# A change to a kernel

A Trainium2 kernel in raw Bass. Each change is traced through the code before it is run; then its result is given, and at the end why.

## The inputs

From the reference program:

~~~python
D_MODEL = 2048
BATCH = 1
SEQ = 256
DEPTH = 1
DEC_BATCH = 8
DEC_SEQ = 1
PAST_LEN = 2048
PAGE_SIZE = 128
F32 = jnp.float32
HEAD_DIM = 128
RET_HEADS = D_MODEL // (2 * HEAD_DIM)
NSA_HEADS = D_MODEL // (2 * HEAD_DIM)
NSA_KV_HEADS = 2
RET_W = RET_HEADS * HEAD_DIM
NSA_W = NSA_HEADS * HEAD_DIM
KV_W = NSA_KV_HEADS * HEAD_DIM
MIX_W = RET_W + NSA_W
RET_CHUNK = 128
RET_ROPE_THETA = 10000.0
ROPE_THETA = 500000.0
ROT_DIM = HEAD_DIM // 4
CMP_BLOCK = 64
SEL_TOPK = 16
WINDOW = 512
WIN_Q_BLOCK = 128
SEL_Q_BLOCK = 64
N_GROUPS = 4
EXPERTS_PER_GROUP = 8
N_EXPERTS = N_GROUPS * EXPERTS_PER_GROUP
EXPERT_TOPK = 2
D_EXPERT = 512
MOE_BLOCK = 128
LN_EPS = 1e-5
GN_EPS = 1e-5
NEG = -1e30
DEEPNORM_ALPHA = (2 * DEPTH) ** 0.25
DEEPNORM_BETA = (8 * DEPTH) ** -0.25
SPLITS = (RET_W, RET_W, RET_W, RET_W, NSA_W, KV_W, KV_W, KV_W, KV_W, KV_W, KV_W, NSA_HEADS * 3)
IN_W = sum(SPLITS)
kernel_name = 'retnet_nsa_hymba_hmoe_deepnorm_step'
~~~

The reference program's inputs, by name, type and shape:

~~~text
x_prompt: float32 [1, 256, 2048]
x_sample: float32 [8, 1, 2048]
cache_cmp_k: float32 [1, 160, 128, 2, 128]
cache_cmp_v: float32 [1, 160, 128, 2, 128]
cache_sel_k: float32 [1, 160, 128, 2, 128]
cache_sel_v: float32 [1, 160, 128, 2, 128]
cache_win_k: float32 [1, 8, 512, 2, 128]
cache_win_v: float32 [1, 8, 512, 2, 128]
state_ret: float32 [1, 8, 8, 128, 128]
page_table: int32 [8, 16]
w_in: float32 [1, 2048, 6680]
w_cmp_k: float32 [1, 64, 128]
w_cmp_v: float32 [1, 64, 128]
ret_gn_g: float32 [1, 1024]
w_o: float32 [1, 2048, 2048]
ln1_g: float32 [1, 2048]
ln1_b: float32 [1, 2048]
w_group: float32 [1, 2048, 4]
b_group: float32 [1, 4]
w_expert: float32 [1, 2048, 32]
b_expert: float32 [1, 32]
w_gate: float32 [1, 32, 2048, 512]
w_up: float32 [1, 32, 2048, 512]
w_down: float32 [1, 32, 512, 2048]
ln2_g: float32 [1, 2048]
ln2_b: float32 [1, 2048]
~~~

## The kernel

This version passes the check below. Parts that the changes do not touch are left out, as marked.

~~~python
from contextlib import ExitStack
import numpy as np
import concourse.bass as bass
from concourse import mybir
F32 = mybir.dt.float32
I32 = mybir.dt.int32
ALU = mybir.AluOpType
F32R = mybir.dt.float32r
ACT = mybir.ActivationFunctionType
AX_X = mybir.AxisListType.X
P = 128
D = 2048
KT = D // P
NP_TOK, NS_TOK = 256, 8
T = NP_TOK + NS_TOK
TOK = ((0, 128), (128, 128), (256, 8))
DH = 128
H = 8
KV = 2
# ... lines 20 to 24 left out
CHUNK = 512
PAST, PAGE, CB = 2048, 128, 64
NPAGE = PAST // PAGE
NBLK = PAST // CB
WIN = 512
TOPK = 16
NG, EPG, NE, DE = 4, 8, 32, 512
BS = 32
# ... lines 33 to 55 left out
def _layout(parts):
    at, places = 0, {}
# ... lines 58 to 64 left out
def constants():
    p = np.arange(P)
    log_g = np.log1p(-np.exp2(-5.0 - np.arange(H, dtype=np.float64)))
    rel = p[None, :] - p[:, None]
    dmask = np.concatenate([np.where(rel >= 0, np.exp(np.maximum(rel, 0) * g), 0.0) for g in log_g], 1)
# ... lines 70 to 102 left out
    row = np.arange(64)
# ... lines 104 to 107 left out
    to_half = np.concatenate([((np.arange(16)[:, None] == ((4 * h + r32 // 8) * 2 + r32 // G % 2)[None]) * 1.0) for h in (0, 1)], 1)
    mine = np.where(np.arange(32)[:, None] // 8 == np.arange(4)[None], 0.0, NEG)
    sample = [
        ("own", eye8), ("own_add", (eye8 - 1.0) * -NEG),
# ... lines 112 to 118 stand in the diff
class Counter:
    def __init__(self, eng, sem):
        self.eng, self.sem, self.base, self.k, self.i, self.per = eng, sem, 0, 0, None, 0
# ... lines 122 to 128 left out
    def link(self, ins):
        ins.then_inc(self.sem, 1)
        self.k += 1
        self.eng.wait_ge(self.sem, self.value())
class Memory:
    pass
def view(base, first, *dims):
    v = base[:, first:first + int(np.prod(dims))]
    if len(dims) == 1:
        return v
    names = "abcd"[:len(dims)]
    return v.rearrange(f"p ({' '.join(names)}) -> p {' '.join(names)}", **dict(zip(names, dims)))
class Taker:
    def __init__(self, base, first, end):
        self.base, self.at, self.end = base, first, end
    def __call__(self, *dims):
        v = view(self.base, self.at, *dims)
        self.at += int(np.prod(dims))
        assert self.at <= self.end, (self.at, self.end)
        return v
# ... lines 149 to 154 left out
END = XT0 + KT * T
T_WIDE = 2 * P + BS
KEEP = 1000 + T_WIDE - T
SLOT = 4 * CHUNK
NSLOT = 17
# ... lines 160 to 164 left out
GROUP_COLS = KV_COLS + tuple(NQ + 2 * DH * r for r in range(4)) + tuple(
    c + 2 * DH * r for r in range(4) for c in (RQ, RK, RV, RG))
N_TILES = 2 * len(GROUP_COLS)
Q_TILE, R_TILE = 12, 20
FRONT_SLOTS = 3
G_Q, G_RQ, G_RK, G_KV5, G_KVW, G_RV, G_RG = range(7)
N_WIN = 6
PLACE = tuple((2 + s) % NSLOT for s in range(NSLOT))
# ... lines 173 to 179 stand in the diff
    c_ = lambda n, r=P: cst[0:r, CP[n][0]:CP[n][0] + CP[n][1]]
    ident = c_("ident")
    take = Taker(arena, 0, KVC)
    ring = take(FRONT_SLOTS, KT, 2 * DH)
# ... lines 184 to 207 left out
    s_t, rows = m.s_t, m.rows
    names = (
        "consts_in gl_in wrep_in gn_in tile_done a_free v_free k_copied k_roped k_tok tok_in kv_out v_copied "
# ... lines 211 to 219 stand in the diff
    kv5 = s_t[:, G_KV5].rearrange("p (s x) -> p x s", x=8)
    kvw = s_t[:, G_KVW, 0:32].rearrange("p (s x) -> p x s", x=4)
# ... lines 222 to 228 stand in the diff
    def _(sp):
        for pair, col in enumerate(GROUP_COLS):
            if pair >= FRONT_SLOTS:
# ... lines 232 to 241 stand in the diff
        window_in(sp, a, m, 1)
        sp.wait_ge(S["wsl_free"], N_UNITS // 2 - 1)
        window_in(sp, a, m, 4)
    @block.gpsimd
    def _(pool):
        pool.memset(zero, 0.0).then_inc(S["zero_ready"], 1)
        pool.memset(w_gl, 0.0).then_inc(S["zero_ready"], 1)
        for g in (0, 1):
            src = a["page_table"][4 * g:4 * g + 4, :].rearrange("s n -> (s n)").unsqueeze(1).unsqueeze(2)
            pool.dma_start(page_of[:, g:g + 1], src.broadcast_to([64, 2, 1])).then_inc(S["rows_in"], 16)
# ... lines 252 to 257 stand in the diff
                for s in range(NS_TOK):
# ... lines 259 to 264 stand in the diff
                pool.dma_start(wsl[:, u // 2 % 2], a[("w_cmp_k", "w_cmp_v")[kind]][rows8 * 8:rows8 * 8 + 8, :]
                               .unsqueeze(0).broadcast_to([P, 8, DH])).then_inc(wsl_in[u // 2 % 2], 16)
            if u >= 2:
                pool.wait_ge(S["gath_free"], u - 1)
            at = (g * 4 + rows8 // 2) * 2 + rows8 % 2
            pool.indirect_dma_start(
                out=gath[:, g].rearrange("p a b -> p (a b)"), out_offset=None,
# ... lines 272 to 288 stand in the diff
        act.dma_start(gl_packed, a["w_gl"]).then_inc(S["gl_in"], 16)
        for t in (0, 1):
            act.dma_start(wrep[t * CB:(t + 1) * CB, 0, :], a["w_cmp_k"]).then_inc(S["wrep_in"], 16)
            act.dma_start(wrep[t * CB:(t + 1) * CB, 1, :], a["w_cmp_v"]).then_inc(S["wrep_in"], 16)
        def tok_out(p):
            act.wait_ge(S["k_tok"], p + 1)
            A.copy(tok[:, p], ps[:, 2 + p % 2, :].rearrange("p (t c) -> p t c", t=2)).then_inc(S["tok_in"], 1)
# ... lines 296 to 298 left out
            act.dma_start(dst[:, 2:4, :] if "_w" in name else dst, tok[:, p]).then_inc(S["kv_out"], 16)
        def take_tile(n):
            act.wait_ge(S["tile_done"], n + 1)
            bank = ps[:, n % 2, 0:T]
# ... lines 303 to 338 left out
        def retained(h):
            act.wait_ge(S["r_tr"], h + 1)
            u = h % 2
            A.copy(v_tok[:, u], ps[:, 2 + u, 0:256].rearrange("p (t d) -> p t d", t=2))
            A.activation(k_dec[:, u], ps[:, 2 + u, 256:512].rearrange("p (t d) -> p t d", t=2), ACT.Copy,
                         scale=c_("k_dec")[:, h:h + 1]).then_inc(S["r_kv"], 1)
        for n in range(N_TILES + 3):
# ... lines 346 to 390 left out
            if Q_TILE + 3 <= n < R_TILE + 3:
                i = n - Q_TILE - 3
                act.wait_ge(S["n_o"], i + 1)
                A.copy(ft[:, H + i, 0:NP_TOK], ps[:, 7, 0:NP_TOK]).then_inc(S["n_out"], 1)
            if n >= R_TILE + 6:
                r, j = (n - R_TILE) // 8, (n - R_TILE) % 8
                if j in (6, 7):
                    h = 2 * r + j - 6
# ... lines 399 to 406 stand in the diff
        done = m.dve = Counter(v, m.dve_done)
        causal = c_("causal")
        sin_n, cos_n = c_("sin_n", 32), c_("cos_n", 32)
        def rope_low(xt, n, keep):
            v.wait_ge(S["a_free"], n + 1)
# ... lines 412 to 416 left out
        def rope_full(n):
# ... lines 418 to 421 left out
            v.wait_ge(S["tile_done"], n + 1)
            bank = ps[:, n % 2, 0:T]
# ... lines 424 to 443 left out
        def shares(i):
            u, kv, g = i % 2, i // G, i % G
            v.wait_ge(S["n_exp"], i + 1)
            if i == 0:
                v.wait_ge(S["gates_in"], 1)
            v.tensor_tensor(probc[:, u], probc[:, u], c_("cmp_ok").rearrange("p (t k) -> p t k", t=2), ALU.mult)
            done.link(v.reciprocal(rc[:, u], sm[:, u]))
            gate0 = g * 3 + kv * 12
            v.tensor_tensor(rc[:, u, :, 0:2], rc[:, u, :, 0:2], gates[:, :, gate0 + 1:gate0 + 3], ALU.mult)
            done.link(v.tensor_tensor(rc[:, u, :, 2:3], rc[:, u, :, 2:3], gates[:, :, gate0:gate0 + 1], ALU.mult))
            v.tensor_tensor(probc[:, u], probc[:, u], rc[:, u, :, 2:3].broadcast_to([P, 2, 4]), ALU.mult)
            v.tensor_tensor(prob0[:, u], prob0[:, u], rc[:, u, 0, 0:2].unsqueeze(2).broadcast_to([P, 2, P]), ALU.mult)
            done.link(v.tensor_tensor(prob1[:, u], prob1[:, u], rc[:, u, 1, 0:2].unsqueeze(2).broadcast_to([P, 2, 256]), ALU.mult))
            v.sem_inc(S["n_prob"], 1)
# ... lines 458 to 466 left out
        def normed(h):
            u = h % 2
            v.wait_ge(S["r_o"], h + 1)
            bank = ps[:, 4 + u]
# ... lines 471 to 504 left out
            v.sem_inc(S["gath_free"], 1)
            if g:
                v.sem_inc(S["wsl_free"], 1)
# ... lines 508 to 513 left out
        v.tensor_scalar(by_eight[:, :, 1], gather_row, 2, 1, ALU.mult, ALU.add).then_inc(S["rows_ready"], 1)
# ... lines 515 to 517 left out
        pooled = 0
        for n in range(N_TILES + 3):
# ... lines 520 to 523 left out
                v.tensor_tensor(m.seq_row, m.seq_row, eighth, ALU.add).then_inc(S["seq_ready"], 1)
# ... lines 525 to 564 left out
            units = 1 if 3 <= n < 3 + N_FRONT_UNITS or R_TILE < n < N_TILES - 1 and j not in (5, 6) else 0
# ... lines 566 to 570 left out
        v.sem_inc(S["pooled"], 1)
    @block.tensor
    def _(pe):
        def half(n, part):
# ... lines 575 to 585 stand in the diff
                                 start=(k == 0), stop=(k == KT - 1))
            return last
        def to_rows(n, src):
# ... lines 589 to 591 left out
            for t in (0, 1):
                at = t * 256 + kv * P
# ... lines 594 to 596 left out
        def scores(i):
            kv = i // G
            q = q_t[:, i % 3]
            pe.wait_ge(S["n_roped"], i + 1)
            if i:
                pe.wait_ge(S["n_max"], i)
            else:
                pe.wait_ge(S["tok_in"], 6)
                pe.wait_ge(S["c4_in"], 1)
            pe.matmul(ps[:, 2, :], q[:, P:256], kt[:, :, kv, 0:256], start=True, stop=True)
            pe.matmul(ps[:, 3, 0:256], q[:, 0:P], kt[:, :, kv, 0:P], start=True, stop=True)
            for t in (0, 1):
                last = pe.matmul(ps[:, 3, 256 + 4 * t:260 + 4 * t], q[:, t * P:(t + 1) * P], kc4[:, kv, :], start=True, stop=True)
            last.then_inc(S["n_s"], 1)
# ... lines 611 to 687 left out
        def fold_logits():
# ... lines 689 to 691 left out
            pe.matmul(ps[0:NS_TOK, 5, 64:64 + NGL], gl_sb[:, 256:T], c_("fold"), start=True, stop=True).then_inc(S["gl_fold"], 1)
        def compress():
# ... lines 694 to 697 left out
                              c_("blk2"), start=True, stop=True)
            for t in (0, 1):
# ... lines 700 to 716 stand in the diff
            if 2 <= n <= 7:
                p, kv = (n - 2) // 2, n % 2
                pe.wait_ge(S["k_roped"], n - 1)
                to_rows(n - 2, kt[:, p, kv] if p < 2 else ck_t[:, kv])
            if 7 <= n <= 12:
                pe.wait_ge(S["a_free"], n)
# ... lines 723 to 734 left out
            if late and j == 7:
                turn_out(2 * r)
# ... lines 737 to 745 stand in the diff
            if Q_TILE + 1 <= n < R_TILE + 1:
                scores(n - Q_TILE - 1)
# ... lines 748 to 753 left out
def pages_in(pool, a, m, i):
    name, b = (("sel_k", i) if i < NS_TOK else ("sel_v", i - NS_TOK))
    pool.indirect_dma_start(out=m.pages[i % 4].rearrange("p a b -> p (a b)"), out_offset=None, in_=a[name],
                            in_offset=bass.IndirectOffsetOnAxis(ap=m.seq_row[:, b:b + 1], axis=0)).then_inc(m.page_full[i % 4], 16)
# ... lines 758 to 760 left out
def phase_s(nc, block, a, o, m, sem):
    arena, ps, xt, ident, tr = m.arena, m.ps, m.xt, m.cst[:, 0:P], m.s_t
    (_, CP), (_, CS), _ = constants()
    s_ = lambda n, r=P: m.ct[0:r, CS[n][0]:CS[n][0] + CS[n][1]]
    pages, windows = m.pages, m.windows
# ... lines 766 to 780 stand in the diff
    mx, nm, sums, rc = (w(2, 2) for _ in range(4))
    m32 = w(32)
# ... lines 783 to 789 left out
    pt_w, pt_n, pt_c = view(pt0, 1024, 2, P), view(pt0, 1280, 2, 2, 32), view(pt0, 1408, 2, 64)
    flat = outs.rearrange("p a b -> p (a b)")
    cmpt, kct, imp8 = view(flat, 0, NBLK + 1, NBLK + 1), view(flat, 0, KV, KV * P), view(flat, 1620, 256)
# ... lines 793 to 812 stand in the diff
        state_in(2)
        sp.wait_ge(front["gath_free"], N_UNITS)
        sp.wait_ge(front["wsl_free"], N_UNITS // 2)
        for b in (2, 3, 5):
# ... lines 817 to 866 stand in the diff
        pool.wait_ge(S["s_cpout"], 96)
    @block.scalar
    def _(act):
        A = nc.scalar
# ... lines 871 to 874 left out
        def turned_probs(h):
            act.wait_ge(S["s_pt"], h + 1)
            A.copy(pt[:, h], ps[:, h, :].rearrange("p (j r) -> p j r", j=4)).then_inc(S["s_pt_a"], 1)
        def keep_out(q):
            act.wait_ge(S["s_vst"], 2 * q + 2)
            A.copy(outs[:, 2 * q:2 * q + 2, :], ps[:, 4 + q, :].rearrange("p (b d) -> p b d", b=2)).then_inc(S["s_out_a"], 1)
        for i in range(2 * NS_TOK):
            if i >= 2:
                act.wait_ge(S["s_scored"], i - 1)
            for c in range(5):
# ... lines 885 to 893 stand in the diff
            if i == 11:
# ... lines 895 to 900 left out
        act.wait_ge(S["s_var"], 1)
        A.activation(std[0:64, :], agg[0:64, 1:2], ACT.Sqrt, bias=m.cst[0:64, CP["eps"][0]:CP["eps"][0] + 1]).then_inc(S["s_std"], 1)
        keep_out(2)
        act.wait_ge(S["s_ft"], 1)
        A.copy(xt[:, 0:H, NP_TOK:T], ps[:, 2, 256:320].rearrange("p (s h) -> p h s", h=H)).then_inc(S["s_ftin"], 1)
        act.wait_ge(S["s_ot"], 1)
        A.copy(xt[:, H:2 * H, NP_TOK:T], ps[:, 0, 0:64].rearrange("p (s h) -> p h s", h=H)).then_inc(S["s_fin"], 1)
        act.wait_ge(S["s_fin"], 1)
        act.wait_ge(S["s_ftin"], 1)
# ... lines 910 to 927 stand in the diff
                                   SCALE, sel[:, h].unsqueeze(1).broadcast_to([P, 4, P]), ALU.mult, ALU.add)
# ... lines 929 to 931 left out
            v.tensor_reduce(mx[:, h, 1:2], probw[:, h, :], AX_X, ALU.max).then_inc(S["s_peak"], 1)
# ... lines 933 to 940 left out
        def shares(h):
            v.wait_ge(S["s_tot"], h + 1)
            done.link(v.reciprocal(rc[:, h, :], ps[:, 3, 408:410]))
            done.link(v.tensor_tensor(rc[:, h, :], rc[:, h, :], gate2[:, h, 1:3], ALU.mult))
            v.tensor_scalar(prob[:, h, :], prob[:, h, :], rc[:, h, 0:1], None, ALU.mult)
            v.tensor_scalar(probw[:, h, :], probw[:, h, :], rc[:, h, 1:2], None, ALU.mult).then_inc(S["s_prob"], 1)
        def turned_probs(h):
            v.wait_ge(S["s_pt"], h + 1)
            v.tensor_copy(pt_w[:, h, :], ps[:, 3, 0:P])
            v.tensor_copy(pt_n[0:4, h].rearrange("p a r -> p (a r)"), ps[0:4, 3, 128:192])
            v.tensor_copy(pt_c[:, h, :], ps[:, 3, 192:256]).then_inc(S["s_pt_v"], 1)
# ... lines 952 to 954 left out
        v.wait_ge(front["r_ft"], H)
# ... lines 956 to 958 left out
        for kv in range(KV):
            v.tensor_copy(q_kv[:, kv].rearrange("p (s k g) -> p s k g", s=NS_TOK, k=KV)[:, :, kv, :], qs[:, :, kv, :])
        for h in (0, 1):
            for kv in range(KV):
# ... lines 963 to 976 stand in the diff
        done.link(v.scalar_tensor_tensor(pc, ps[0:64, 3, 0:256].rearrange("p (s b) -> p s b", s=NS_TOK), SCALE,
                                         own_add.broadcast_to([64, 8, NBLK]), ALU.mult, ALU.add))
        done.link(v.tensor_reduce(cm[0:64], prob_c[0:64, :], AX_X, ALU.max))
        v.tensor_scalar(cn[0:64], cm[0:64], -1.0, None, ALU.mult).then_inc(S["s_cmax"], 1)
# ... lines 981 to 986 stand in the diff
        done.link(v.tensor_tensor(pc, pc, own.broadcast_to([64, 8, NBLK]), ALU.mult))
        v.tensor_scalar(prob_c[0:64, :], prob_c[0:64, :], crc[0:64], None, ALU.mult).then_inc(S["s_cprob"], 1)
        state(1)
        v.wait_ge(S["s_imp"], 1)
        v.wait_ge(S["s_in"], N_IN)
        v.wait_ge(front["ret_out"], 16)
# ... lines 993 to 1001 left out
        done.link(v.tensor_tensor(eqt[0:16], eqt[0:16], s_("earlier", 16).rearrange("p (a b) -> p a b", a=NBLK + 1), ALU.mult))
# ... lines 1003 to 1009 stand in the diff
            last = v.tensor_scalar(sel[:, h].rearrange("p (b r) -> p b r", r=4),
                                   ps[:, 3, 336 + 33 * h:368 + 33 * h].unsqueeze(2).broadcast_to([P, NBLK, 4]), 1.0, -NEG, ALU.subtract, ALU.mult)
        done.link(last)
        peaks(0)
# ... lines 1014 to 1028 stand in the diff
        v.wait_ge(S["s_or"], 1)
        done.link(v.bn_stats(stats[0:64, :], ps[0:64, 2, 0:DH]))
        v.bn_aggr(agg[0:64, :], stats[0:64, :]).then_inc(S["s_var"], 1)
        v.wait_ge(S["s_std"], 1)
        done.link(v.reciprocal(std[0:64, :], std[0:64, :]))
        done.link(v.tensor_scalar(o_n[0:64, :], ps[0:64, 2, 0:DH], agg[0:64, 0:1], std[0:64, :], ALU.subtract, ALU.mult))
        v.tensor_tensor(o_n[0:64, :], o_n[0:64, :], rgn[0:64, :], ALU.mult).then_inc(S["s_gated"], 1)
        keep_out(3)
    @block.tensor
    def _(pe):
# ... lines 1039 to 1055 left out
        def scores(i):
            b, kv = i // 2, i % 2
            h = b // 4
            first, final = b % 4 == 0 and kv == 0, b % 4 == 3 and kv == 1
            pe.wait_ge(S["s_keys"], 5 * i + 5)
            for c in range(4):
                pe.matmul(ps[32 * c:32 * c + 32, h, :], own_q(b, kv), keys_t[:, i % 2, c], start=first, stop=final)
            for j in range(4):
                last = pe.matmul(ps[32 * j:32 * j + 32, 2 + 2 * h, 0:P], own_q(b, kv), keys_t[:, i % 2, 4, j * P:(j + 1) * P],
                                 start=first, stop=final)
            last.then_inc(S["s_scored"], 1)
# ... lines 1067 to 1083 left out
        def values(b):
            h, u, i = b // 4, b % 4, NS_TOK + b
            cols = slice((b % 2) * 256, (b % 2) * 256 + 256)
            if b == 0:
                pe.wait_ge(S["s_keys"], 10 * NS_TOK)
# ... lines 1089 to 1094 left out
                for c in range(4):
                    pe.matmul(out[c], pt[:, h, j, 32 * c:32 * c + 32], pages[u][:, 4 * c + j, :], start=(j == 0), stop=False)
# ... lines 1097 to 1103 stand in the diff
            for b in (2 * q, 2 * q + 1):
                for kv in range(KV):
                    at = 8 * b + 4 * kv
# ... lines 1107 to 1127 stand in the diff
                sk = tr[:, G_KV5, :].rearrange("p (s x) -> p x s", x=8)
                wk = tr[:, G_KVW, 0:32].rearrange("p (s x) -> p x s", x=4)
                for kv in range(KV):
                    pe.matmul(ps[0:64, 3, 0:256], q_kv[:, kv, :], kct[:, kv, :], start=(kv == 0), stop=(kv == 1))
                for h in (0, 1):
                    for br, new in ((0, [sk[:, 4 + kv, 4 * h:4 * h + 4] for kv in range(KV)]), (1, [wk[:, kv, 4 * h:4 * h + 4] for kv in range(KV)])):
                        at = 256 + 8 * h + 4 * br
# ... lines 1135 to 1142 stand in the diff
            if i == 8:
                pe.wait_ge(S["s_rank"], 1)
# ... lines 1145 to 1151 left out
                turn_back(0)
            if i == 12:
# ... lines 1154 to 1159 stand in the diff
        values(1)
        totals(1)
        values(2)
        turn_probs(1)
# ... lines 1164 to 1172 stand in the diff
        pe.transpose(ps[:, 2, 256:320], o_n[0:64, :], id64).then_inc(S["s_ft"], 1)
        values(7)
        fold(2)
        fold(3).then_inc(S["s_ot"], 1)
def project_in(sp, a, m, n):
    slot = PLACE[n]
    sp.dma_start(view(m.arena, slot * SLOT, KT, P), a["w_o"].rearrange("(k p) n -> p k n", p=P)[:, :, n * P:(n + 1) * P]
                 ).then_inc(m.full[slot], 16)
def phase_m(nc, a, o, m, sem):
    arena, ps, xt = m.arena, m.ps, m.xt
    _, _, (cr, CR) = constants()
    r_ = lambda n, r=P: m.cr[0:r, CR[n][0]:CR[n][0] + CR[n][1]]
    ident = r_("ident")
    ring = view(arena, 0, NSLOT, SLOT)
# ... lines 1187 to 1210 left out
    keys, above, wide, place = sm(NE), sm(NE), sm(NE), sm(NE)
# ... lines 1212 to 1222 left out
    at_block, in_block, prod = view(ye, 1536, 3, NE), view(ye, 1632, 3, NE), view(ye, 1728, 2, 3, NE)
# ... lines 1224 to 1229 left out
    S = {n: sem(n) for n in names.split()}
# ... lines 1231 to 1253 left out
    own, spare = by_use[0:5], by_use[5:]
# ... lines 1255 to 1258 left out
    shares, total, less, spread_of = ends(2, 8), ends(2, 4), ends(2), ends(2)
# ... lines 1260 to 1280 left out
    with nc.Block() as block:
# ... lines 1282 to 1572 left out
                def link(ins, name):
                    if over is None:
                        done.link(ins)
                    else:
                        ins.then_inc(S[name], 1)
                        v.wait_ge(S[name], over + 1)
# ... lines 1579 to 1768 left out
        def _(pe):
# ... lines 1770 to 1850 left out
            def hidden(slots, landed, release, freed, between=None):
                for i in range(4):
# ... lines 1853 to 1857 left out
                    for kk in range(4):
                        k = 4 * i + kk
                        for q in range(4):
                            s, at = slots[first + 2 * (q // 2)], kk * CHUNK + q % 2 * (CHUNK // 2)
# ... lines 1862 to 1899 left out
            def spread(c):
# ... lines 1901 to 1903 left out
                row = slice(BS * c, BS * c + 1)
# ... lines 1905 to 2023 left out
def trunk(nc, a, o):
    with ExitStack() as ctx:
        m = Memory()
        keep_t = ctx.enter_context(nc.sbuf_tensor("keep", [P, KEEP], F32))
        m.arena = ctx.enter_context(nc.sbuf_tensor("arena", [P, END], F32))
        m.ps = ctx.enter_context(nc.psum_tensor("ps", [P, 8, 512], F32))
        def sem(name):
            return ctx.enter_context(nc.semaphore(name))
        def dram(name, shape, dt=F32):
            return nc.dram_tensor(name, shape, dt).ap()
        m.xt = view(m.arena, XT0, KT, T)
# ... lines 2035 to 2041 stand in the diff
        m.windows = view(m.arena, 16512, N_WIN, 2 * WIN)
        m.ct = m.small(constants()[1][0].shape[1])
        m.full = [sem(f"full{n}") for n in range(NSLOT)]
        m.page_full = [sem(f"page_full{n}") for n in range(4)]
        m.win_full = [sem(f"win_full{n}") for n in range(N_WIN)]
        m.kv5_d = dram("sample_kv", (NS_TOK, 8, DH))
        m.kvw_d = dram("sample_kvw", (NS_TOK, 4, DH))
# ... lines 2049 to 2052 left out
        m.dve_done, m.act_done = sem("dve_done"), sem("act_done")
        own = []
        def take(name):
            own.append(nc.alloc_semaphore(name=name))
# ... lines 2057 to 2082 left out
        "w_in": i["w_in"][0], "w_gl": tiles(i["w_in"][0][:, GL:]),
# ... lines 2084 to 2104 left out
~~~

## The check

Each version is built for the chip and then run in the instruction-level simulator with its race detector on. The run must end, and the outputs must be finite and agree with the reference within bounds. A version can fail by a data race, a semaphore race, a deadlock, NaN or inf, wrong values, a read of memory that it has not written, or a refusal by the build. The simulator fills memory that was never written with NaN and refuses most reads of bytes that still belong to an earlier tile.

## Change 1, to the kernel above

~~~diff
--- before.py
+++ after.py
@@ -112,7 +112,8 @@
         ("to_kv", ((seq * 2 + head // G)[:, None] == np.arange(16)[None]) * 1.0),
         ("to_half", to_half), ("mine", np.concatenate([mine, mine], 1)),
         ("fold32", np.tile(np.eye(32), (4, 1))), ("same_row", (r32[:, None] == r32[None]) * 1.0),
-        ("gamma", np.tile(np.exp(log_g)[:, None], (P // H, 1))),
+        ("gamma", np.repeat(np.exp(log_g), P // H)[:, None]),
+        ("heads", (np.arange(120)[None] == 56 + p[:, None] // 16) * 1.0),
         ("earlier", np.tile((b33[None] < b33[:, None]).reshape(1, -1) * 1.0, (16, 1))),
     ]
     return _layout(prompt), _layout(sample), _layout(router)
@@ -173,7 +174,9 @@
 N_EARLY = 2
 N_PAIRS = 9
 N_UNITS, N_FRONT_UNITS = 32, 9
-ND = 8
+ND, V_WIDE, V_NEW = 8, 12416, 22656
+EARLY_PAGES = (18, 24)
+SPREAD_OWN, SPREAD_RUNS, SPREAD_V = 1, 2, 3
 def phase_f(nc, block, a, o, m, sem):
     arena, ps, ft, cst = m.arena, m.ps, m.xt, m.cst
     _, CP = constants()[0]
@@ -211,9 +214,9 @@
         "cw_ready c4_ready c4_in gl_done gl_ev gl_fold gates_in gate_out zero_ready win_moved "
         "n_copied n_roped n_s n_max n_exp n_prob n_pt a_pt v_pt n_o n_out "
         "r_q r_k r_v r_g r_tr r_kv r_attd r_s r_s1 r_o r_var r_std r_on r_turn r_ft ret_out "
-        "gl_wide seq_in seq_ready ct_in s_rows s_rows_in s_kept pooled rows_in rows_ready gath_free wsl_free ")
+        "gl_wide seq_in seq_ready ct_in s_rows s_rows_in s_kept pooled s_spread rows_in rows_ready gath_free wsl_free ")
     S = {n: sem(n) for n in names.split()}
-    loaded = [sem("loaded0"), sem("loaded1")]
+    loaded = [sem(f"loaded{part}") for part in range(4)]
     w_full = [[sem(f"w_full{j}_{part}") for part in (0, 1)] for j in range(FRONT_SLOTS)]
     gathered, wsl_in = [sem("gathered0"), sem("gathered1")], [sem("wsl_in0"), sem("wsl_in1")]
     w_in = a["w_in"].rearrange("(k p) n -> p k n", p=P)
@@ -222,7 +225,8 @@
     by_head = lambda g: s_t[:, g].rearrange("p (s h) -> p h s", h=H)
     kv_rows = {SK: lambda kv: kv5[:, 4 + kv], WK: lambda kv: kvw[:, kv], CK: lambda kv: kv5[:, kv],
                CV: lambda kv: kv5[:, 2 + kv], SV: lambda kv: kv5[:, 6 + kv], WV: lambda kv: kvw[:, 2 + kv]}
-    m.front = S
+    m.runs, m.v_wide = view(cst, CP["dmask"][0], ND, P), view(arena, V_WIDE, NS_TOK * P)
+    m.front, m.columns = S, sem("s_kq")
     is_rope_r = lambda n: n >= R_TILE and (n - R_TILE) % 8 < 4
     v_reads = [is_rope_r(n) for n in range(N_TILES)]
     @block.sync
@@ -232,10 +236,14 @@
                 sp.wait_ge(S["tile_done"], 2 * (pair - FRONT_SLOTS) + 2)
             if pair == 1:
                 sp.dma_start(cst[:, 0:a["const_p"].shape[1]], a["const_p"]).then_inc(S["consts_in"], 16)
+            if pair == 0:
+                for part in range(4):
+                    k4 = slice(4 * part, 4 * part + 4)
+                    sp.dma_start(x[:, k4, :], a["x_t"].rearrange("p (k t) -> p k t", k=KT)[:, k4, :]).then_inc(loaded[part], 16)
+                    sp.dma_start(ring[:, 0, k4, :], w_in[:, k4, col:col + 2 * DH]).then_inc(loaded[part], 16)
+                continue
             for part in (0, 1):
                 k8 = slice(8 * part, 8 * part + 8)
-                if pair == 0:
-                    sp.dma_start(x[:, k8, :], a["x_t"].rearrange("p (k t) -> p k t", k=KT)[:, k8, :]).then_inc(loaded[part], 16)
                 sp.dma_start(ring[:, pair % FRONT_SLOTS, k8, :], w_in[:, k8, col:col + 2 * DH]).then_inc(w_full[pair % FRONT_SLOTS][part], 16)
         sp.wait_ge(S["gath_free"], N_UNITS - 1)
         window_in(sp, a, m, 0)
@@ -252,6 +260,7 @@
         pool.dma_start(half_of[:, 0:8], a["half_of"]).then_inc(S["rows_in"], 16)
         pool.wait_ge(S["rows_ready"], 1)
         pool.wait_ge(S["consts_in"], 16)
+        pool.wait_ge(w_full[1][1], 16)
         for u in range(N_UNITS):
             kind, rows8, g = u // 16, u // 2 % 8, u % 2
             if u == N_FRONT_UNITS + 2:
@@ -259,6 +268,11 @@
                     pool.dma_start(m.seq_row[:, s:s + 1], a["page_table"][s].unsqueeze(1).unsqueeze(2).broadcast_to([NPAGE, 8, 1])
                                    ).then_inc(S["seq_in"], 16)
                 pool.dma_start(eighth, a["eighth_of"]).then_inc(S["seq_in"], 16)
+            if u in EARLY_PAGES:
+                pool.wait_ge(S["n_out"], H)
+                pool.wait_ge(S["kv_out"], 160)
+                pool.wait_ge(S["seq_ready"], 1)
+                pages_in(pool, a, m, EARLY_PAGES.index(u))
             if g == 0:
                 if u >= 4:
                     pool.wait_ge(S["wsl_free"], u // 2 - 1)
@@ -272,17 +286,20 @@
                 in_=a[("cmp_k", "cmp_v")[kind]].rearrange("r (a c) -> (r a) c", a=2),
                 in_offset=bass.IndirectOffsetOnAxis(ap=unit_row[:, at:at + 1], axis=0),
             ).then_inc(gathered[g], 16)
-        pool.wait_ge(S["n_out"], H)
-        pool.wait_ge(S["kv_out"], 160)
-        pool.wait_ge(S["seq_ready"], 1)
-        pages_in(pool, a, m, 0)
-        pages_in(pool, a, m, 1)
+        pool.memset(view(arena, V_NEW, 4 * KV * DH), 0.0).then_inc(S["s_spread"], 1)
         for b in (2, 3):
             pool.wait_ge(S["tile_done"], N_TILES - 8 + 2 * b)
             pages_in(pool, a, m, b)
+        pool.wait_ge(S["r_attd"], H)
+        pool.tensor_copy(m.runs.rearrange("p d (h f) -> p d h f", h=H),
+                         ident.rearrange("p (f d) -> p d f", d=ND).unsqueeze(2).broadcast_to([P, ND, H, P // ND])).then_inc(S["s_spread"], 1)
+        pool.wait_ge(S["tile_done"], N_TILES)
+        pool.wait_ge(S["a_free"], sum(not f for f in v_reads))
+        pool.tensor_copy(m.v_wide.rearrange("p (x f) -> p x f", f=P // ND),
+                         s_t[:, G_RV, :].unsqueeze(2).broadcast_to([P, 64, P // ND])).then_inc(S["s_spread"], 1)
         pool.wait_ge(S["s_rows_in"], 1)
-        pool.dma_start(m.kv5_d.rearrange("s x d -> (s x) d"), rows[0:64, 2, :]).then_inc(S["s_kept"], 16)
-        pool.dma_start(m.kvw_d.rearrange("s x d -> (s x) d"), rows[0:32, 3, :]).then_inc(S["s_kept"], 16)
+        pool.dma_start(m.kv5_d.rearrange("s x d -> (s x) d"), rows[0:64, 1, :]).then_inc(S["s_kept"], 16)
+        pool.dma_start(m.kvw_d.rearrange("s x d -> (s x) d"), rows[0:32, 2, :]).then_inc(S["s_kept"], 16)
     @block.scalar
     def _(act):
         A = nc.scalar
@@ -399,8 +416,8 @@
                     act.wait_ge(S["r_var"], h + 1)
                     A.activation(rstd[:, h % 2], agg[:, h % 2, :, 1], ACT.Sqrt, bias=c_("eps")).then_inc(S["r_std"], 1)
         act.wait_ge(S["s_rows"], 1)
-        A.copy(rows[0:64, 1:3, :], ps[0:64, 2, 128:384].rearrange("p (g d) -> p g d", g=2))
-        A.copy(rows[0:32, 3, :], ps[0:32, 2, 384:512]).then_inc(S["s_rows_in"], 1)
+        A.copy(rows[0:64, 0:2, :], ps[0:64, 2, 128:384].rearrange("p (g d) -> p g d", g=2))
+        A.copy(rows[0:32, 2, :], ps[0:32, 2, 384:512]).then_inc(S["s_rows_in"], 1)
         act.wait_ge(S["gate_out"], 16)
     @block.vector
     def _(v):
@@ -575,11 +592,9 @@
             if part == 0 and n >= 2:
                 name = "v_free" if v_reads[n - 2] else "a_free"
                 pe.wait_ge(S[name], sum(f == v_reads[n - 2] for f in v_reads[0:n - 1]))
-            if n == 0:
-                pe.wait_ge(loaded[part], 16)
             slot = n // 2 % FRONT_SLOTS
             if n % 2 == 0:
-                pe.wait_ge(w_full[slot][part], 16 * (n // 2 // FRONT_SLOTS + 1))
+                pe.wait_ge(w_full[slot][part], 16 * (n // 2 // FRONT_SLOTS + (slot > 0)))
             cols = slice(n % 2 * DH, n % 2 * DH + DH)
             for k in range(8 * part, 8 * part + 8):
                 last = pe.matmul(ps[:, n % 2, 0:T], ring[:, slot, k, cols], x[:, k, :],
@@ -700,17 +715,32 @@
                 last = pe.matmul(ps[0:4, 4, 256:512], c_("blk4")[:, 4 * t:4 * t + 4], cw[:, 1, t, :],
                                  start=(t == 0), stop=(t == 1))
             last.then_inc(S["c4_ready"], 1)
+        def sample_columns(ready):
+            pe.wait_ge(S["s_spread"], SPREAD_RUNS)
+            for bank, g in ((4, G_RK), (1, G_RQ)):
+                for d in range(ND):
+                    last = pe.matmul(ps[:, bank, 64 * d:64 * d + 64], m.runs[:, d], s_t[:, g, :], start=True, stop=True)
+            last.then_inc(ready, 1)
         def sample_rows():
             pe.wait_ge(S["a_free"], sum(not f for f in v_reads))
             pe.wait_ge(S["r_kv"], H)
             for at, g in ((1, G_RG), (2, G_KV5)):
                 pe.transpose(ps[0:64, 2, at * P:(at + 1) * P], s_t[:, g], ident)
             pe.transpose(ps[0:32, 2, 3 * P:4 * P], s_t[:, G_KVW, 0:32], ident).then_inc(S["s_rows"], 1)
-        for n in range(N_TILES + 3):
+        def first_pair():
+            for part in range(4):
+                pe.wait_ge(loaded[part], 32)
+                for n in (0, 1):
+                    for k in range(4 * part, 4 * part + 4):
+                        last = pe.matmul(ps[:, n, 0:T], ring[:, 0, k, n * DH:n * DH + DH], x[:, k, :], start=(k == 0), stop=(k == KT - 1))
+                    if part == 3:
+                        last.then_inc(S["tile_done"], 1)
+        first_pair()
+        for n in range(1, N_TILES + 3):
             last_tile = n >= N_TILES
             r, j = (n - R_TILE) // 8, (n - R_TILE) % 8
             late = n >= R_TILE + 5
-            if not last_tile:
+            if 1 < n < N_TILES:
                 half(n, 0)
             if n == 1:
                 pe.wait_ge(S["consts_in"], 16)
@@ -737,9 +767,10 @@
                 outputs(2 * r + 1)
             if last_tile and j == 0:
                 sample_rows()
+                sample_columns(m.columns)
             if late and j == 0:
                 turn_out(2 * r - 1)
-            if not last_tile:
+            if 1 < n < N_TILES:
                 half(n, 1).then_inc(S["tile_done"], 1)
             if n == 11:
                 branch_logits()
@@ -766,15 +797,14 @@
     w = Taker(arena, 4096, 8192)
     s_old, prod = [w(ND, DH) for _ in range(3)], w(ND, DH)
     w = Taker(arena, 12288, 16512)
-    k_row, q_row, v_row = w(64), w(64), w(DH)
-    o_sum, halves = w(DH), w(64)
-    o_wide = view(m.cst, CP["dmask"][0], ND, DH)
+    k_row, q_row = w(ND, NS_TOK), w(ND, NS_TOK)
+    v_row = view(m.cst, CP["dmask"][0], NS_TOK, DH)
     pt0 = w(1536)
+    assert w.at == V_WIDE + 1536
     prob, probw, prob_c = w(2, CHUNK + 4), w(2, P + 4), w(256)
     q_own = w(2 * 256 + 32)
-    w = Taker(arena, 22656, 24576)
-    q_kv = w(KV, 64)
-    v_new = w(2, 2, KV * DH)
+    w = Taker(arena, V_NEW, 24576)
+    v_new, q_kv = w(2, 2, KV * DH), w(KV, 64)
     osum, o_n, gnr, rgn = w(DH), w(DH), w(DH), w(DH)
     gate, gate2 = w(3), w(2, 3)
     score, selrow = w(NBLK + 1), w(NBLK + 1)
@@ -793,20 +823,19 @@
     eqt = view(pt0, 0, NBLK + 1, NBLK + 1)
     own_q = lambda b, kv: q_own[:, 64 * b + 32 * kv:64 * b + 32 * kv + 32]
     names = (
-        "s_in s_kqv s_st_new s_st_o s_osum s_or s_var s_std s_gated s_ft s_ftin s_q s_kct s_kct_in s_c s_cexp s_cmax s_cprob "
+        "s_in s_kq_in s_v s_v_in s_st_new s_st_o s_osum s_or s_var s_std s_gated s_ft s_ftin s_q s_kct s_kct_in s_c s_cexp s_cmax s_cprob "
         "s_imp s_rank s_selb s_turned s_keys s_scored s_peak s_mxt s_top s_back s_nm s_exp s_tot s_prob s_pt s_pt_a s_pt_v "
         "s_vst s_out_a s_out_v s_ot s_fin s_cpout ")
     S = {n: sem(n) for n in names.split()}
+    S["s_kq"] = m.columns
     st_in, st_out = [sem(f"s_st_in{n}") for n in range(3)], [sem(f"s_st_out{n}") for n in range(3)]
-    units = lambda t, u, f: t[:, :, 64 * f + ND * u:64 * f + ND * (u + 1), :].rearrange("s h d e -> (s h) (d e)")
+    by_run = lambda t: t.rearrange("h (f d) e -> (h f) (d e)", d=ND)
     N_IN, KEPT = 128, 32
     front = m.front
     @block.sync
     def _(sp):
         def state_in(u):
-            for f in (0, 1):
-                sp.dma_start(s_old[u % 3][64 * f:64 * f + 64].rearrange("p d e -> p (d e)"), units(a["state"], u, f)
-                             ).then_inc(st_in[u % 3], 16)
+            sp.dma_start(s_old[u % 3].rearrange("p d e -> p (d e)"), by_run(a["state"][u])).then_inc(st_in[u % 3], 16)
         sp.wait_ge(front["tile_done"], N_TILES)
         state_in(0)
         state_in(1)
@@ -817,50 +846,67 @@
             window_in(sp, a, m, b)
         def state_out(u):
             sp.wait_ge(S["s_st_new"], u + 1)
-            for f in (0, 1):
-                sp.dma_start(units(o["s_ret"][0], u, f), s_old[u % 3][64 * f:64 * f + 64].rearrange("p d e -> p (d e)")
-                             ).then_inc(st_out[u % 3], 16)
-        for b in range(NS_TOK):
-            if b < NS_TOK - 2:
-                state_out(b)
-            if 1 <= b < NS_TOK - 2:
-                sp.wait_ge(st_out[(b - 1) % 3], 32 * ((b - 1) // 3 + 1))
-                sp.wait_ge(S["s_st_o"], b)
-                state_in(b + 2)
+            sp.dma_start(by_run(o["s_ret"][0, u]), s_old[u % 3].rearrange("p d e -> p (d e)")).then_inc(st_out[u % 3], 16)
+        def state_next(u):
+            sp.wait_ge(st_out[u % 3], 16 * (u // 3 + 1))
+            sp.wait_ge(S["s_st_o"], u + 1)
+            state_in(u + 3)
+        def window_next(b):
             sp.wait_ge(S["s_turned"], 10 * (b + 1))
             window_in(sp, a, m, b + N_WIN)
-        state_out(6)
+        window_next(0)
+        state_out(0)
+        window_next(1)
+        state_out(1)
+        state_next(0)
+        window_next(2)
+        window_next(3)
+        state_next(1)
+        state_out(2)
+        window_next(4)
+        state_out(3)
+        state_next(2)
+        window_next(5)
+        window_next(6)
+        state_next(3)
+        state_out(4)
+        window_next(7)
+        state_next(4)
+        state_out(5)
         for b in (6, 7):
             sp.wait_ge(S["s_vst"], b - 5)
             window_in(sp, a, m, NS_TOK + b)
-        state_out(7)
+            state_out(b)
         for n in range(3):
-            sp.wait_ge(st_out[n], 32 * len(range(n, NS_TOK, 3)))
+            sp.wait_ge(st_out[n], 16 * len(range(n, NS_TOK, 3)))
         sp.wait_ge(S["s_st_o"], NS_TOK)
         project_in(sp, a, m, 0)
-        sp.wait_ge(S["s_osum"], 1)
+        sp.wait_ge(S["s_osum"], NS_TOK)
         for n in range(1, N_EARLY):
             project_in(sp, a, m, n)
         sp.wait_ge(front["kv_out"], 160)
         sp.wait_ge(front["win_moved"], 32)
     @block.gpsimd
     def _(pool):
+        pool.wait_ge(front["s_spread"], SPREAD_OWN)
         pool.wait_ge(front["gate_out"], 16)
         pool.dma_start(gate[0:64, :], m.ps_g.rearrange("s (h t) -> (s h) t", t=3)).then_inc(S["s_in"], 16)
         pool.dma_start(gnr[0:64, :], a["gn_rows"]).then_inc(S["s_in"], 16)
-        pool.wait_ge(front["s_kept"], KEPT)
-        for h in (0, 1):
-            pool.dma_start(v_new[0:4, h, 0, :], m.kv5_d[4 * h:4 * h + 4, 6:8, :].rearrange("s x d -> s (x d)")).then_inc(S["s_in"], 16)
-            pool.dma_start(v_new[0:4, h, 1, :], m.kvw_d[4 * h:4 * h + 4, 2:4, :].rearrange("s x d -> s (x d)")).then_inc(S["s_in"], 16)
-            pool.dma_start(gate2[:, h, :], m.ps_g[4 * h:4 * h + 4, :].rearrange("s (h t) -> (s h) t", t=3).unsqueeze(0).broadcast_to([4, 32, 3])
-                          ).then_inc(S["s_in"], 16)
-        for n, out in enumerate(("s_ck", "s_cv", "s_sk", "s_sv")):
-            pool.dma_start(o[out].rearrange("a s t k d -> (a s t) k d"), m.kv5_d[:, 2 * n:2 * n + 2, :]).then_inc(S["s_cpout"], 16)
-        for n, out in enumerate(("s_wk", "s_wv")):
-            pool.dma_start(o[out][0, :, WIN - 1, :, :], m.kvw_d[:, 2 * n:2 * n + 2, :]).then_inc(S["s_cpout"], 16)
         for i in range(4, 12):
             pool.wait_ge(S["s_turned"], 10 * (i - 3))
             pages_in(pool, a, m, i)
+            if i == 4:
+                pool.wait_ge(front["s_kept"], KEPT)
+                for h in (0, 1):
+                    pool.dma_start(v_new[0:4, h, 0, :], m.kv5_d[4 * h:4 * h + 4, 6:8, :].rearrange("s x d -> s (x d)")).then_inc(S["s_in"], 16)
+                    pool.dma_start(v_new[0:4, h, 1, :], m.kvw_d[4 * h:4 * h + 4, 2:4, :].rearrange("s x d -> s (x d)")).then_inc(S["s_in"], 16)
+                    pool.dma_start(gate2[:, h, :], m.ps_g[4 * h:4 * h + 4, :].rearrange("s (h t) -> (s h) t", t=3).unsqueeze(0).broadcast_to([4, 32, 3])
+                                  ).then_inc(S["s_in"], 16)
+            if i == 5:
+                for n, out in enumerate(("s_ck", "s_cv", "s_sk", "s_sv")):
+                    pool.dma_start(o[out].rearrange("a s t k d -> (a s t) k d"), m.kv5_d[:, 2 * n:2 * n + 2, :]).then_inc(S["s_cpout"], 16)
+                for n, out in enumerate(("s_wk", "s_wv")):
+                    pool.dma_start(o[out][0, :, WIN - 1, :, :], m.kvw_d[:, 2 * n:2 * n + 2, :]).then_inc(S["s_cpout"], 16)
         for i in range(12, 16):
             pool.wait_ge(S["s_vst"], i - 11)
             pages_in(pool, a, m, i)
@@ -885,9 +931,13 @@
                 n = 5 * i + c
                 act.wait_ge(S["s_turned"], n + 1)
                 A.copy(keys_t[:, i % 2, c], ps[:, 5 + n % 3, :]).then_inc(S["s_keys"], 1)
-            if i == 0:
+            if i == 1:
                 act.wait_ge(S["s_kct"], 1)
-                A.copy(kct.rearrange("p a b -> p (a b)"), ps[:, 1, :]).then_inc(S["s_kct_in"], 1)
+                A.copy(kct.rearrange("p a b -> p (a b)"), ps[:, 3, :]).then_inc(S["s_kct_in"], 1)
+            if i == 1:
+                act.wait_ge(S["s_v"], 1)
+                A.copy(v_row[:, 0:4].rearrange("p s e -> p (s e)"), ps[:, 4, :]).then_inc(S["s_v_in"], 1)
+                A.copy(v_row[:, 4:8].rearrange("p s e -> p (s e)"), ps[:, 1, :]).then_inc(S["s_v_in"], 1)
             if i == 2:
                 act.wait_ge(S["s_cmax"], 1)
                 A.activation(prob_c[0:64, :], prob_c[0:64, :], ACT.Exp, bias=cn[0:64], accum_out=csum[0:64]).then_inc(S["s_cexp"], 1)
@@ -910,18 +960,23 @@
     @block.vector
     def _(v):
         done = m.dve
-        def state(u):
-            s, wide = s_old[u % 3], lambda row: row[:, ND * u:ND * (u + 1)].unsqueeze(2).broadcast_to([P, ND, DH])
-            done.link(v.tensor_tensor(prod, v_row.unsqueeze(1).broadcast_to([P, ND, DH]), wide(k_row), ALU.mult))
-            v.wait_ge(st_in[u % 3], 32 * (u // 3 + 1))
+        def own_columns(bank, row):
+            own = s_("heads")[:, 56:64].unsqueeze(1).broadcast_to([P, 64, H])
+            kept = view(prod.rearrange("p d e -> p (d e)"), 0, 64, H)
+            done.link(v.tensor_tensor(kept, ps[:, bank, :].rearrange("p (x h) -> p x h", h=H), own, ALU.mult))
+            v.tensor_reduce(row.rearrange("p d s -> p (d s)"), kept, AX_X, ALU.add).then_inc(S["s_kq_in"], 1)
+        def state(b):
+            s, wide = s_old[b % 3], lambda row: row[:, :, b].unsqueeze(2).broadcast_to([P, ND, DH])
+            done.link(v.tensor_tensor(prod, v_row[:, b].unsqueeze(1).broadcast_to([P, ND, DH]), wide(k_row), ALU.mult))
+            v.wait_ge(st_in[b % 3], 16 * (b // 3 + 1))
             v.scalar_tensor_tensor(s, s, s_("gamma"), prod, ALU.mult, ALU.add).then_inc(S["s_st_new"], 1)
-            v.wait_ge(S["s_st_new"], u + 1)
-            v.tensor_tensor(prod if u else o_wide, s, wide(q_row), ALU.mult).then_inc(S["s_st_o"], 1)
-            v.wait_ge(S["s_st_o"], u + 1)
-            if u:
-                done.link(v.tensor_tensor(o_wide, o_wide, prod, ALU.add))
-            if u == ND - 1:
-                v.tensor_reduce(o_sum, o_wide.rearrange("p d e -> p e d"), AX_X, ALU.add).then_inc(S["s_osum"], 1)
+            v.wait_ge(S["s_st_new"], b + 1)
+            v.tensor_tensor(prod, s, wide(q_row), ALU.mult).then_inc(S["s_st_o"], 1)
+            v.wait_ge(S["s_st_o"], b + 1)
+            for d in (4, 2):
+                done.link(v.tensor_tensor(prod[:, 0:d], prod[:, 0:d], prod[:, d:2 * d], ALU.add))
+            v.tensor_tensor(v_row[:, b], prod[:, 0], prod[:, 1], ALU.add).then_inc(S["s_osum"], 1)
+            v.wait_ge(S["s_osum"], b + 1)
         def peaks(h):
             v.wait_ge(S["s_scored"], 8 * h + 8)
             v.scalar_tensor_tensor(prob[:, h, 0:CHUNK].rearrange("p (j k) -> p j k", j=4), ps[:, h, :].rearrange("p (j k) -> p j k", j=4),
@@ -963,14 +1018,14 @@
                 last = v.tensor_copy(q_own[:, 256 * h:256 * h + 288].rearrange("p (b x) -> p b x", b=4)[:, :, 36 * kv:36 * kv + 4],
                                      qs[:, 4 * h:4 * h + 4, kv, :])
         last.then_inc(S["s_q"], 1)
-        v.tensor_tensor(halves, ident[:, 0:64], ident[:, 64:P], ALU.add)
-        v.wait_ge(S["s_kqv"], 1)
-        v.tensor_copy(k_row, ps[:, 4, 0:64])
-        v.tensor_copy(q_row, ps[:, 4, 64:P])
-        done.link(v.tensor_copy(v_row, ps[:, 4, P:2 * P]))
+        v.wait_ge(front["ct_in"], 16)
+        v.wait_ge(S["s_kq"], 1)
+        own_columns(4, k_row)
+        v.wait_ge(S["s_kq_in"], 1)
+        own_columns(1, q_row)
+        v.memset(pt_n, 0.0)
         v.memset(prob[:, :, CHUNK:CHUNK + 4], NEG)
         done.link(v.memset(probw[:, :, P:P + 4], NEG))
-        v.wait_ge(front["ct_in"], 16)
         v.wait_ge(S["s_c"], 1)
         own_add, own = s_("own_add", 64).unsqueeze(2), s_("own", 64).unsqueeze(2)
         pc = prob_c[0:64, :].rearrange("p (s b) -> p s b", s=NS_TOK)
@@ -981,6 +1036,8 @@
         for h in (0, 1):
             v.scalar_tensor_tensor(prob[0:32, h, CHUNK:CHUNK + 4], ps[0:32, 3, 256 + 8 * h:260 + 8 * h], SCALE, s_("mine", 32)[:, 0:4], ALU.mult, ALU.add)
             v.scalar_tensor_tensor(probw[0:32, h, P:P + 4], ps[0:32, 3, 260 + 8 * h:264 + 8 * h], SCALE, s_("mine", 32)[:, 4:8], ALU.mult, ALU.add)
+        v.wait_ge(S["s_v_in"], 2)
+        v.wait_ge(S["s_kq_in"], 2)
         state(0)
         v.wait_ge(S["s_cexp"], 1)
         done.link(v.reciprocal(crc[0:64], csum[0:64]))
@@ -1003,7 +1060,7 @@
         done.link(v.tensor_tensor(cmpt[0:16], cmpt[0:16], eqt[0:16], ALU.add))
         done.link(v.tensor_reduce(selrow[0:16, :], cmpt[0:16], AX_X, ALU.add))
         v.tensor_scalar(selrow[0:16, :], selrow[0:16, :], float(TOPK), None, ALU.is_lt).then_inc(S["s_rank"], 1)
-        v.tensor_tensor(rgn[0:64, :], gnr[0:64, :], m.rows[0:64, 1, :], ALU.mult)
+        v.tensor_tensor(rgn[0:64, :], gnr[0:64, :], m.rows[0:64, 0, :], ALU.mult)
         state(2)
         v.wait_ge(S["s_selb"], 1)
         for h in (0, 1):
@@ -1014,15 +1071,15 @@
         state(3)
         top(0)
         negated(0)
+        shares(0)
         state(4)
-        shares(0)
+        turned_probs(0)
         state(5)
-        turned_probs(0)
         peaks(1)
         top(1)
         negated(1)
+        shares(1)
         state(6)
-        shares(1)
         turned_probs(1)
         state(7)
         keep_out(1)
@@ -1097,7 +1154,7 @@
             for j in range(4):
                 pe.matmul(out[j], pt_w[:, h, 32 * j:32 * j + 32], windows[:, i % N_WIN, j * 256:(j + 1) * 256], start=False, stop=(j == 3))
             for r in (0, 1):
-                pe.matmul(out[1 + r], pt_n[0:4, h, r, :], v_new[0:4, h, r, :], start=False, stop=True)
+                pe.matmul(out[1 + r], pt_n[:, h, r, :], v_new[:, h, r, :], start=False, stop=True)
             pe.matmul(out[0], pt_c[:, h, 32 * h:32 * h + 32], m.pooled[:, 1, h, :], start=False, stop=True).then_inc(S["s_vst"], 1)
         def fold(q):
             pe.wait_ge(S["s_out_v" if q % 2 else "s_out_a"], q // 2 + 1)
@@ -1107,21 +1164,23 @@
                     last = pe.matmul(ps[:, 0, at:at + 4], outs[:, b, kv * DH:(kv + 1) * DH], s_("fold32")[:, at % 32:at % 32 + 4],
                                      start=True, stop=True)
             return last
-        for f in (0, 1):
-            rows = ps[64 * f:64 * f + 64, 4]
-            pe.matmul(rows[:, 0:64], tr[:, G_RK, :], ident[:, 64 * f:64 * f + 64], start=True, stop=True)
-            pe.matmul(rows[:, 64:P], tr[:, G_RQ, :], ident[:, 64 * f:64 * f + 64], start=True, stop=True)
-            last = pe.matmul(rows[:, P:2 * P], tr[:, G_RV, :], ident, start=True, stop=True)
-        last.then_inc(S["s_kqv"], 1)
+        def retained(samples):
+            pe.wait_ge(S["s_osum"], samples[-1] + 1)
+            for b in samples:
+                last = pe.matmul(ps[0:64, 2, 0:DH], s_("heads")[:, 56 - H * b:120 - H * b], v_row[:, b],
+                                 start=(b == 0), stop=(b == NS_TOK - 1))
+            return last
         for i in range(2 * NS_TOK + 1):
             if i < 2 * NS_TOK:
                 turns(i)
-            if i == 0:
+            if i == 1:
                 pe.wait_ge(front["pooled"], 1)
                 for g in (0, 1):
                     for kv in range(KV):
-                        last = pe.transpose(ps[:, 1, kv * 256 + g * P:kv * 256 + (g + 1) * P], m.pooled[:, 0, g, kv * DH:(kv + 1) * DH], ident)
+                        last = pe.transpose(ps[:, 3, kv * 256 + g * P:kv * 256 + (g + 1) * P], m.pooled[:, 0, g, kv * DH:(kv + 1) * DH], ident)
                 last.then_inc(S["s_kct"], 1)
+            if i:
+                scores(i - 1)
             if i == 1:
                 pe.wait_ge(S["s_kct_in"], 1)
                 pe.wait_ge(S["s_q"], 1)
@@ -1135,8 +1194,13 @@
                         for kv in range(KV):
                             last = pe.matmul(ps[0:32, 3, at:at + 4], q_kv[:, kv, 32 * h:32 * h + 32], new[kv], start=(kv == 0), stop=(kv == 1))
                 last.then_inc(S["s_c"], 1)
-            if i:
-                scores(i - 1)
+            if i == 1:
+                pe.wait_ge(S["s_kq_in"], 2)
+                pe.wait_ge(front["s_spread"], SPREAD_V)
+                for b in range(NS_TOK):
+                    last = pe.matmul(ps[:, 4 - 3 * (b // 4), b % 4 * DH:(b % 4 + 1) * DH], m.v_wide[:, b * P:(b + 1) * P], ident,
+                                     start=True, stop=True)
+                last.then_inc(S["s_v"], 1)
             if i == 5:
                 pe.wait_ge(S["s_cprob"], 1)
                 pe.matmul(ps[0:16, 3, 0:256], s_("to_kv", 64), prob_c[0:64, :], start=True, stop=True).then_inc(S["s_imp"], 1)
@@ -1154,6 +1218,7 @@
                 totals(0)
             if i == 14:
                 turn_probs(0)
+        retained(range(0, 6))
         turn_peaks(1)
         values(0)
         turn_back(1)
@@ -1164,9 +1229,8 @@
         values(3)
         values(4)
         fold(0)
-        pe.wait_ge(S["s_osum"], 1)
-        pe.matmul(ps[0:64, 2, 0:DH], halves, o_sum, start=True, stop=True).then_inc(S["s_or"], 1)
         values(5)
+        retained(range(6, NS_TOK)).then_inc(S["s_or"], 1)
         fold(1)
         values(6)
         pe.wait_ge(S["s_gated"], 1)
@@ -2035,7 +2099,7 @@
         m.pooled = view(m.arena, KVC, 2, 2, KV * DH)
         m.cst = view(m.arena, CONST, MISC - CONST)
         m.small = Taker(m.arena, MISC, XT0)
-        m.s_t, m.rows = m.small(7, 64), m.small(4, DH)
+        m.s_t, m.rows = m.small(7, 64), m.small(3, DH)
         m.seq_row = m.small(NS_TOK).bitcast(I32)
         m.ps_g = dram("sample_gates", (NS_TOK, NGL))
         m.pages = [view(m.arena, at, NPAGE, KV * DH) for at in (24576, 28672, 8192, 0)]
~~~

### Trace

1. The hunks in order:
- Constants: `gamma` changes layout; `heads` (128x120) is new.
- Names: `ND, V_WIDE, V_NEW`, `EARLY_PAGES`, the `SPREAD_*` values, semaphore `s_spread`, `loaded` 2 to 4, `m.runs` over `dmask`, `m.v_wide`, `m.columns`.
- SP front: pair 0 loads in four parts.
- Pool front: waits on `w_full[1][1]`, early pages, memset at `V_NEW`, two spreads; `rows` indices shift by one.
- ACT front: the same shift.
- PE front: `half`, `first_pair`, `sample_columns` (banks 4 and 1).
- Phase S: the arena maps, state by sample instead of by unit, SP and Pool order, `kct` to bank 3, `v_row` through banks 4 and 1, `own_columns`, `state`, DVE order, K of the `pt_n` matmul, `retained` in bank 2.
- Trunk: `rows` goes from 4 to 3.

2. First loads. Each `loaded[part]` receives two DMAs, 32 in all, and `pe.wait_ge(loaded[part], 32)` needs both. `first_pair` accumulates tile 0 in bank 0 and tile 1 in bank 1, start at k=0, stop at k=15. `tile_done` becomes 1, then 2. The loop skips `half` for n=1. Slot 0 next serves pair 3: `16 * (1 + 0)` = 16, its first `w_full[0]` load. Slot 1 at pair 1 needs 16 and at pair 4 needs 32. Pool's `w_full[1][1] >= 16` can be met only by pair 1, because pair 4 is issued after `tile_done` 4. The counts agree.

3. Does an early page block Pool? N_TILES = 2*26 = 52. ACT reaches `n_out` 8 at n=22. DVE pools units 0..8 at n=3..11, 9 at n=21, and unit 18 at n=32. Pool stops at u=18 until n=22 is over, while units up to 17 are already issued. The `seq_ready` increment and the last `kv_out` are in omitted lines; the inputs of `seq_ready` leave at u=11. No printed cycle exists. The page destinations 24576 and 28672 keep their three explicit waits.

4. Does the memset at 22656..23680 hit a front buffer? `gath_free` 31 guards windows 0 and 1 and `wsl_free` 15 and 16 guard windows 4 and 5, which fits gath and wsl ending at 22656. The memset follows the wait on `n_out` 8 at u=18, so attention buffers there would be finished. The front allocation is omitted and shows no other occupant.

5. `m.runs` overwrites `dmask`. Pool waits `r_attd` 8, after every masked head. The copy gives runs[p,d,16h+f] = 1 where p = 8f+d, so PE puts feature 8f+d in row 16h+f. `s_t` for RQ and RK comes from tiles up to 47, before the last `r_attd` on DVE if DVE makes that increment. `own_columns` multiplies by heads[:,56:64], one where h = p//16, and sums: row[d,s] is the wanted value. `gamma` repeated 16 times has the same p//16 layout.

6. Banks of `sample_columns` at n=52. Bank 1 held tile 51, a non-rope tile, and `sample_rows` waits for all of `a_free`. Bank 4 held head 6; `turn_out(6)` stands at n=51 and depends on normalised data. The output bank of `turn_out` is omitted. Does DVE read while PE writes? `s_kq` orders DVE after, and `s_kq_in` 2 orders the later `v_row` matmuls after both reads.

7. Does `v_wide` reach `v_row` correctly? Pool waits `tile_done` 52 and all `a_free`, so RV is in `s_t`. v_wide[p, 128b+16h+f] = v(b,h)[p]; the matmul with `ident` turns it. b=0..3 go to bank 4 and b=4..7 to bank 1, and ACT copies both after `s_v`. `v_row` reuses the bytes of `m.runs`, whose PE readers are earlier than `s_v`; the Trainium skill states that matmuls complete in order. `scores(8)` first writes banks 1 and 4 and waits for `s_keys` 45, after those ACT copies. The front buffers under 12416..13440 are omitted; PE's last `outputs` precedes `tile_done` 52.

8. Phase S map: 12288 + 64 + 64 = 12416, `pt0` ends at 13952, and the assert holds. `v_wide` covers `pt0` 0..1024; `pt_n` sits at 1280..1408. `eqt` needs 1089 columns, is written after `s_imp`, thus after PE's i=1 reads, and stops short of `pt_n`. The remaining 1032 + 264 + 256 + 544 end at 16048, under 16512. From 22656, 1024 for `v_new` then 128 for `q_kv`: the same sum as before. In `small`, `heads` adds 120 columns and `rows` gives back 128.

9. K=128 for `pt_n` and `v_new`. Are partitions 4..127 finite? DVE memsets all of `pt_n` before `turned_probs`; Pool memsets `v_new` and waits `SPREAD_OWN` before the row DMAs. `s_in` still totals 8 DMAs, 128. No NaN enters.

10. `kct` in bank 3 at i=1: PE waits `pooled`, transposes, runs `scores(0)` on banks 0 and 2, then waits `s_kct_in` before writing bank 3 again. ACT copies at i=1 after five key copies, none of which needs PE past `turns(1)`. PE then needs `s_kq_in` 2 and `s_spread` 3, neither of which needs ACT's later work. ACT waits on `s_v`; it ends.

11. State pipeline. For b=0: product, `st_in[0]` 16, update, output product, adds over 4 and 2, then `v_row[:,0]`, each linked. For b=3: slot 0, `st_in` 32; `state_next(0)` waited `st_out[0]` 16 and `s_st_o` 1. For b=7: slot 1, `st_in[1]` 48, after `state_next(4)` with `st_out[1]` 32. The final waits are 48, 48 and 32. The `by_run` stride of h is 16 runs of 1024 elements, so the merge is regular.

12. Does SP wait in a circle? `state_next(1)` sits behind `s_turned` 40 and `state_next(2)` behind 50; PE reaches these with windows 0..5. Windows 6 and 7 are issued at `s_turned` 10 and 20. `state_in(5)` needs `s_st_new` 4, and state(3) is ahead of `top(0)`. Window 14 waits `s_vst` 1, then `state_out(6)` needs state(6), after `shares(1)`, which PE's `totals(1)` feeds after `values(1)`. Window 15 serves only `values(7)`. PE's `retained(range(0, 6))` needs state(5); DVE reaches it after `turned_probs(0)`, fed at i=14. No circle.

13. `retained` accumulates in bank 2, rows 0..63, started at b=0, with b=6,7 added after `values(5)`. Would another start clear the bits? Printed writes between go to bank 3 (`totals`), banks 1 and 3 (probabilities), banks 4..6 (values) and bank 0 (`fold`). The banks of `turn_peaks` and `turn_back` are omitted. Column m = 8b + p//16 matches (s h), and PE reads `v_row` after `s_osum`. The bank 2 scores were consumed by `peaks(0)`.

14. `project_in` 0 covers 4096..6144 and waits for `st_out` and `s_st_o` 8; slot 3 covers `prod` and waits for `s_osum` 8. The `rows` shift is consistent: 0 is RG, 1 is KV5, 2 is KVW, and `rgn` reads 0.

15. No printed line yields a fault. The riskiest new access is Pool's early write at 12416 and 22656 over front buffers; the printed closing lines are the waits on `n_out`, `r_attd`, `tile_done` and `a_free`. Next is the split bank 2 group. The forecast is a pass, with a data race as the main remainder.

Verdict before the run: it passes the check (chance of passing: 71 in 100).

### Result

The version failed with a data race.

~~~text
RaceCondition: Single-core race (core 0)
READ(arena) without proper synchronization with prior op WRITE(arena) which is DVE instruction #552, but this READ is only synchronized with DVE instructions through #551.
Prior Instruction I-3525 : DVE Memset wait:S[r_ft]>=8 out=[dt.float32@arena_set+15504:[[52040, 128], [1, 544]]] mode=Const constant=0 
Current Instruction I-3817 :  PE Matmult wait:S[s_keys]>=5 out=[dt.float32@ps_set:[[4096, 32], [1, 512]]] in=[dt.float32@arena_set+32768:[[52040, 128], [1, 512]], dt.float32@arena_set+15504:[[52040, 128], [1, 32]]] start_tensor_calc=True stop_tensor_calc=False tile_size=(128, 32) tile_position=(0, 0) 
~~~

## Trying a fix

The current instruction is PE's first matmul of `scores(0)`: it waits for `s_keys` 5 and reads 32 columns at byte offset 15504 as `own_q(0, 0)`, the start of `q_own`. The prior one, DVE #552, is the memset of those 544 columns after `r_ft` 8; PE is ordered only through #551. DVE announces the finished `q_own` by `s_q`, on the last query copy. In the old order PE waited for `s_q` in the i == 1 block and only then called `scores(0)`. The change put `scores(i - 1)` ahead of that block, and `s_keys` counts ACT's key copies, which order nothing on `q_own`. The repair can supply `s_q` before `scores(0)`. Moving the wait there keeps the new order and still covers the later reads of `q_kv`. The other matmuls of the block keep `s_kct_in`, `s_kq_in` and `s_spread` in front.

~~~diff
--- before.py
+++ after.py
@@ -1180,9 +1180,10 @@
                         last = pe.transpose(ps[:, 3, kv * 256 + g * P:kv * 256 + (g + 1) * P], m.pooled[:, 0, g, kv * DH:(kv + 1) * DH], ident)
                 last.then_inc(S["s_kct"], 1)
+            if i == 1:
+                pe.wait_ge(S["s_q"], 1)
             if i:
                 scores(i - 1)
             if i == 1:
                 pe.wait_ge(S["s_kct_in"], 1)
-                pe.wait_ge(S["s_q"], 1)
                 sk = tr[:, G_KV5, :].rearrange("p (s x) -> p x s", x=8)
                 wk = tr[:, G_KVW, 0:32].rearrange("p (s x) -> p x s", x=4)
~~~

`s_q` 1 follows the memset and all copies into `q_own`, so every `scores` call reads finished queries. DVE raises it before it waits for `s_kq` or `s_c`, and PE has issued the last front work by then, so no circle arises. No count or space changes. The remaining risk is a second fault that this stop hid, above all in the later state pipeline or in the split bank 2 group, whose neighbours are partly left out. Chance of passing: 75 in 100.

The patched version passed the check.

The run confirms that the wait before `scores` closes the race; the patched version was not run on a chip. The patch cures the fault. It gives up only a start of `scores(0)` ahead of `s_q`, the overlap that was the fault, and no other printed place needs mending. The cause's "byte offset 15504" is false: the number counts float32 columns. The run tested no other hunk alone.

## Why change 1 failed

The rule is the one that the Trainium skill gives in "Trainium Architecture — The Big Picture": engines run in parallel and are ordered only by semaphores, so unsynchronised access to the same memory is a real hazard. Before the change, `pe.wait_ge(S["s_q"], 1)` at `i == 1` also protected `scores(0)`, which has no wait of its own for the queries. A chip could otherwise read zeros or old bytes as queries. How often that would happen is not run.

The trace in hindsight. Step 10 went wrong. It followed exactly this order, "transposes, runs `scores(0)` on banks 0 and 2", but checked only banks and waits that could block. It assumed the matmul's SBUF operand was ready. Step 1 did not list the move at all, although the diff prints `scores(i - 1)` as an added line above and a removed line below. Step 15's "No printed line yields a fault" is therefore false: the diff prints `scores(i - 1)` ahead of the `s_q` wait. The step looked to Pool's writes for the remaining risk, so its data-race remainder named another place.

Step 3 has a harmless false claim: units up to 17 are not issued by n=22. Unit 17 waits for `gath_free` 16, and by the step's own pooling count unit 15 is pooled at n=29, so the `n_out` wait is already met when Pool reaches u=18. The same step places the `seq_ready` increment in omitted lines, but the line with `.then_inc(S["seq_ready"], 1)` is printed; the lines just before and just after it are left out.

To carry over. When a change moves a call ahead of a block on the same engine, list the waits in that block and check each operand the call reads or writes, SBUF inputs as well as PSUM banks, against the waits that still precede it.
